# A change to a kernel

A Trainium2 kernel in raw Bass. Each change is traced through the code before it is run; then its result is given, and at the end why.

## The inputs

From the reference program:

~~~python
D_MODEL = 1024
BATCH = 1
SEQ = 256
DEPTH = 1
MIX_WIDTH = D_MODEL
RWKV_WIDTH = MIX_WIDTH // 2
POOL_WIDTH = MIX_WIDTH - RWKV_WIDTH
HEAD_SIZE = 64
N_HEADS = RWKV_WIDTH // HEAD_SIZE
D_DECAY_LORA = max(32, int(round(1.8 * RWKV_WIDTH ** 0.5 / 32)) * 32)
D_AAA_LORA = max(32, int(round(1.8 * RWKV_WIDTH ** 0.5 / 32)) * 32)
D_GATE_LORA = max(32, int(round(0.6 * RWKV_WIDTH ** 0.8 / 32)) * 32)
POOL_WINDOWS = (2, 4, 8, 16)
N_POOL_GROUPS = len(POOL_WINDOWS)
POOL_GROUP = POOL_WIDTH // N_POOL_GROUPS
D_FF = 256 * ((8 * D_MODEL // 3 + 255) // 256)
SPLIT_SIZES = (RWKV_WIDTH, RWKV_WIDTH, RWKV_WIDTH, D_DECAY_LORA, D_AAA_LORA, D_GATE_LORA, POOL_WIDTH)
RWKV_COLS = sum(SPLIT_SIZES[:6])
IN_COLS = sum(SPLIT_SIZES)
RMS_EPS = 1e-6
GN_EPS = 64e-5
L2_EPS = 1e-12
MIX_WIDTH_2 = D_MODEL
HEAD_DIM = 64
SWA_Q_HEADS = 8
SWA_KV_HEADS = 2
SWA_GROUP = SWA_Q_HEADS // SWA_KV_HEADS
WINDOW = 128
BLOCK = 128
DIFF_HEADS = 4
DIFF_VDIM = 2 * HEAD_DIM
Q_BLOCK = 128
def setup_inputs(seed=0):
    out = dict(first_inputs(seed))
    for name, value in second_inputs(seed + 1).items():
        if name != "x":
            out[name + "_2"] = value
    return out
def setup_inputs(seed=0):
    import zlib
    import numpy as np
    out = dict(_drawn_inputs(seed))
    spreads = {}
    factors = {'w_lora_up': 5.965,
     'a0': 3.165,
     'ln_b': 2.758,
     'g_mix_2': 3.094,
     'sinks_2': 8.0,
     'g_diff_2': 5.406,
     'g_cross_2': 8.0,
     'g_mem_2': 8.0,
     'g_mlp_2': 9.703,
     'g_final_2': 7.953}
    for name, (base, spread) in spreads.items():
        noise = np.random.default_rng([zlib.crc32(name.encode()), seed]).standard_normal(out[name].shape)
        drawn = base * np.exp(spread * noise) if base else spread * noise
        out[name] = __import__('jax').numpy.asarray(drawn.astype(out[name].dtype))
    for name, factor in factors.items():
        out[name] = (out[name] * factor).astype(out[name].dtype)
    return out
~~~

## The kernel

This version passes the check below. Parts that the changes do not touch are left out, as marked.

~~~python
import math
from contextlib import ExitStack
import numpy as np
import concourse.bass as bass
from concourse import mybir
F32 = mybir.dt.float32
F32R = mybir.dt.float32r
I32 = mybir.dt.int32
ALU = mybir.AluOpType
ACT = mybir.ActivationFunctionType
AX_X = mybir.AxisListType.X
P = 128
D = 1024
T = 256
NT = T // P
KC = D // P
# ... lines 17 to 19 left out
FC = FF // P
# ... lines 21 to 24 left out
WINDOWS = (2, 4, 8, 16)
PAD = max(WINDOWS)
RMS_EPS = 1e-6
NORM_EPS = 1e-5
GN_EPS = 64e-5
# ... lines 30 to 36 stand in the diff
LEAD = 4
B_FFN1 = 0
B_WIN = B_FFN1 + 3 * FC
N_WIN = 18
B_WOUT = B_WIN + N_WIN
B_FFN2 = B_WOUT + KC
B_CKV = B_FFN2 + 3 * FC
N_CKV = 2 * KC
B_WIN2 = B_CKV + N_CKV
N_WIN2 = 18
B_WOUT2 = B_WIN2 + N_WIN2
# ... lines 48 to 61 left out
CONST_COLS = {}
# ... lines 63 to 67 left out
    CONST_COLS[_name] = (_at, _n)
    _at += _n
N_CONST = _at
# ... lines 71 to 102 left out
def build(nc, t, out):
    ctx = ExitStack()
    with ctx:
# ... lines 106 to 110 left out
        X = sb("X", [P, NT, D])
        XT = sb("XT", [P, KC, 2 * T], F32R)
        H = sb("H", [P, 3, 2 * T], F32R)
        CON = sb("CON", [P, N_CONST])
# ... lines 115 to 118 left out
        SMALL = sb("SMALL", [P, 512])
        AN = 24 * 1024
        arena = sb("arena", [P, AN])
        PS = [ctx.enter_context(nc.psum_tensor(f"ps{i}", [P, 512], F32)) for i in range(8)]
        def ar(off, *shape):
            n = int(np.prod(shape))
            assert off + n <= AN, (off, shape)
            v = arena[:, off:off + n]
            if len(shape) == 2:
                v = v.rearrange("p (a b) -> p a b", a=shape[0])
            return v
        def con(name, rows=P):
            a, n = CONST_COLS[name]
            return CON[0:rows, a:a + n]
# ... lines 133 to 135 left out
        ident = con("ident")
# ... lines 137 to 144 left out
        SS, MS, RR = SMALL[:, 328:330], SMALL[:, 332:334], SMALL[:, 334:336]
        RFAC = SMALL[:, 380:382]
        RMEM = SMALL[:, 382:384]
# ... lines 148 to 181 left out
        OMK = SMALL[:, 360:360 + NF]
# ... lines 183 to 205 left out
        QKV = ar(0, N_WIN2, T)
        KSW = ar(4608, T)
        RC, RSN = ar(4864, T), ar(5632, T)
        RT = ar(5120, 2, T)
        VT2 = ar(5888, NT, 640)
        SC = ar(7168, 12, 512)
        POSI, POSF, ANG = (ar(9216 + 256 * k, T) for k in range(3))
        RA = [ar(9984 + 256 * k, T) for k in range(4)]
        PTS = ar(13312, 9, 512)
        NMX, SUM, REC, ESK = (ar(17920 + 48 * k, 48) for k in range(4))
        ODJ = ar(0, D)
        ODS = ar(18112, 8)
        ODR = ar(18120, 8)
        ODN = ar(18432, NT, RW)
        LAMV = SMALL[:, 0:320].rearrange("p (a b) -> p a b", a=5)
        SNK = SMALL[:, 320:328]
        NSNK = SMALL[:, 364:372]
        WARM = SMALL[:, 376:377]
        LDOT = SMALL[:, 340:342]
        LEXP = SMALL[:, 342:344]
        NLAM = SMALL[:, 344:345]
        GD8 = SMALL[:, 345:346]
# ... lines 228 to 233 stand in the diff
        CQ = ar(0, KC, T)
        CSC = ar(2048, 4, 512)
        CPT = ar(4096, 4, 512)
        CNM, CSUM, CREC = (ar(6144 + 8 * k, 8) for k in range(3))
        def sems(names):
            return [ctx.enter_context(nc.semaphore(n)) for n in names.split()]
        unit_used, quarter_used, hi_ready, lo_ready = \
            sems("unit_used quarter_used hi_ready lo_ready")
        const_in, table_in, rows_zero, rows_in, first_in, warm_set, mem_in, small_in, gain_in, pos_in = \
            sems("const_in table_in rows_zero rows_in first_in warm_set mem_in small_in gain_in pos_in")
        out_done, = sems("out_done")
        vec_tp, vec_ready, ss, rms, xn, tp, xt_hi = \
            sems("vec_tp vec_ready ss rms xn tp xt_hi")
        xt_ready, x_upd, rrb_mm, rrb_ready, fac_ready = \
            sems("xt_ready x_upd rrb_mm rrb_ready fac_ready")
        g_low, g_raw, g_sum, silu, u_low, u_sum, h_val, h_hi, h_ready = \
            sems("g_low g_raw g_sum silu u_low u_sum h_val h_hi h_ready")
        r_low, r_sum, r_hi, r_ready = \
            sems("r_low r_sum r_hi r_ready")
        w_zero, w_sum, w_lerp, w_mix, lora_act, lora_mm, sw_done, sa_done, cc_ready, k2_ready, pr_ready = \
            sems("w_zero w_sum w_lerp w_mix lora_act lora_mm sw_done sa_done cc_ready k2_ready pr_ready")
        sg_done, sq_ready, ssq_mm, ec_ready, dec_done, kk_ready, bp_ready = \
            sems("sg_done sq_ready ssq_mm ec_ready dec_done kk_ready bp_ready")
        bp_mm, bon_done, tok_mm, tok_ev, nrm_inv, nrm_mm, omk_ready, ec_base = \
            sems("bp_mm bon_done tok_mm tok_ev nrm_inv nrm_mm omk_ready ec_base")
        lk_mm, y_first, x1_mm, x1_ev, mm_mm, mm_ev, mm_ready, t_mm, t_ev, xy_mm, xy_ev, yf_ev, yf_zero = \
            sems("lk_mm y_first x1_mm x1_ev mm_mm mm_ev mm_ready t_mm t_ev xy_mm xy_ev yf_ev yf_zero")
        k2_raw, k2_strict, l_strict, nrm_set, nrm_turn = \
            sems("k2_raw k2_strict l_strict nrm_set nrm_turn")
        t6_mm, t6_ev, y12_mm, y12_ev, s_r_mm, s_r_ev, s_u_mm, s_u_ev, s_y_mm, s_y_ev, s_s_mm, s_s_ev = \
            sems("t6_mm t6_ev y12_mm y12_ev s_r_mm s_r_ev s_u_mm s_u_ev s_y_mm s_y_ev s_s_mm s_s_ev")
        mean_mm, gd_ready, var_mm, gn_inv, gn_mm, gn_std, bias_ready, gain_ready, y_val, y_hi, yt_ready = \
# ... lines 266 to 279 stand in the diff
        block = ctx.enter_context(nc.Block())
        def bc(ap, n):
            return ap.rearrange("p (a b) -> p a b", a=1).broadcast_to([P, n, ap.shape[-1]])
        class Count:
            def __init__(self):
                self.n = 0
            def next(self):
                self.n += 1
                return 1
        RMS_NORMS = (0, 1, 2, 4)
        NTP = {"ffn1": 0, "mix": 1, "ffn2": 2, "mem": 3, "mix2": 4, "cross": 5, "mlp": 6}
        UPD = {"mix": 1, "ffn2": 2, "mix2": 4, "cross": 5, "mlp": 6}
        RRB_N = {"ffn1": 1, "mix": 2, "ffn2": 3, "mem": 4, "mix2": 5}
        JOBS = [("swa", 1, [0, 2]), ("swa", 1, [4, 6]), ("swa", 1, [1, 3]), ("swa", 1, [5, 7]),
                ("swa", 0, [0, 2, 4, 6]), ("swa", 0, [1, 3, 5, 7]),
                ("diff", 1, [0, 2]), ("diff", 1, [1, 3]), ("diff", 1, [4, 6]), ("diff", 1, [5, 7]),
                ("diff", 0, [0, 2, 4, 6]), ("diff", 0, [1, 3, 5, 7])]
        BLOCKS = [[(j, m, kb) for m in range(2) for kb in range(2)] for j in range(4)] + \
                 [[(j, m, 0) for m in range(4)] for j in (4, 5)] + \
# ... lines 299 to 304 stand in the diff
        F_ORDER = (0, 2, 1, 3)
        TOP, BOTTOM = slice(0, 64), slice(64, 128)
        ORDER = list(range(6, 12)) + list(range(6))
        GROUPS = [6, 7, 8, 0, 1, 2, 3, 4, 5]
        BLOCK_AT = {b: (g, i) for g, bs in enumerate(BLOCKS) for i, b in enumerate(bs)}
        @block.sync
        def _(sp):
            def load(n, dn, src):
                if n >= RAW:
                    sp.wait_ge(lo_ready, n - RAW + 1 + dn)
                dst = raw[:, n % RAW, :]
                if len(src.shape) == 3:
                    dst = dst.rearrange("p (c n) -> p c n", c=src.shape[1])
                sp.dma_start(dst, src).then_inc(raw_full[n % RAW], 16)
# ... lines 319 to 321 left out
            def rows(name):
                return t[name][0].rearrange("(j p) n -> p j n", p=P)
# ... lines 324 to 349 left out
            for i, c in enumerate(WIN_COLS):
                load(B_WIN + i, 0, cols("w_in", c))
            for i, c in enumerate((4, 5, 6, 7, 0, 1, 2, 3)):
                load(B_WOUT + i, 0, rows("w_out")[:, c:c + 1, :])
            load_ffn(B_FFN2, "ffn2", False)
            sp.wait_ge(x_upd, 4 * 2)
            sp.dma_start(GFIN, t["final_norm"].rearrange("(a n) -> a n", a=1).broadcast_to([P,
                D])).then_inc(gain_in, 16)
            sp.dma_start(MEMX, t["mem_2"][0].rearrange("(a p) n -> p a n", p=P)).then_inc(mem_in, 16)
            for i in range(N_CKV):
# ... lines 360 to 367 stand in the diff
                load(B_CO + c, 0, rows("w_co_2")[:, c:c + 1, :])
            load(B_MLP, 0, cols("w_up_2", 0))
            up, down = cols("w_up_2"), rows("w_down_2")
            with sp.Fori(0, 10) as i:
                for k in range(3):
                    load(B_MLP + 1 + 2 * k, i * 6, up[:, :, bass.ds(i * (3 * P) + (k + 1) * P, P)])
                    load(B_MLP + 2 + 2 * k, i * 6, down[:, bass.ds(i * 3 + k, 1), :])
            load(B_MLP + 61, 0, cols("w_up_2", 31 * P))
            load(B_MLP + 62, 0, down[:, 30:31, :])
            load(B_MLP + 63, 0, down[:, 31:32, :])
            sp.wait_ge(x_upd, 4 * 5)
            sp.dma_start(GFIN, t["g_final_2"].rearrange("(a n) -> a n", a=1).broadcast_to([P,
                D])).then_inc(gain_in, 16)
# ... lines 381 to 385 left out
        def _(pe):
            def mm(o, st, mv, start=True, stop=True):
                return pe.matmul(o, st, mv, start=start, stop=stop, skip_group_check=True)
            def a_unit(n, dn, bank, after=None):
                pe.wait_ge(lo_ready, n + 1 + dn)
                s = n % RING
                for c in range(KC):
                    if after and c % 2 == 0:
                        pe.wait_ge(xt_ready, 4 * NTP[after] + c // 2 + 1)
                    cs = slice(c * P, (c + 1) * P)
                    mm(bank[:, :], whi[:, s, cs], XT[:, c, :], start=(c == 0), stop=False)
                    last = mm(bank[:, 0:T], wlo[:, s, cs], XT[:, c, 0:T], start=False, stop=(c == KC - 1))
                last.then_inc(unit_used, 1)
            def a_unit_summed(n, bank, after=None):
                pe.wait_ge(lo_ready, n + 1)
                s = n % RING
                for c in range(KC):
                    if after and c % 2 == 0:
                        pe.wait_ge(xt_ready, 4 * NTP[after] + c // 2 + 1)
                    cs = slice(c * P, (c + 1) * P)
                    mm(bank[:, 0:T], whi[:, s, cs], XT[:, c, 0:T], start=(c == 0), stop=False)
                    mm(bank[:, 0:T], whi[:, s, cs], XT[:, c, T:2 * T], start=False, stop=False)
                    last = mm(bank[:, 0:T], wlo[:, s, cs], XT[:, c, 0:T], start=False, stop=(c == KC - 1))
                last.then_inc(unit_used, 1)
# ... lines 410 to 425 left out
            def b_unit(n, dn, act, start=False):
                for tt in range(NT):
                    b_half(n, dn, act, tt, start)
            def b_banks(n, act, tt, quarters):
# ... lines 430 to 433 left out
                for h in range(2):
                    ws = slice(512 * h, 512 * h + 512)
                    bank = PS[2 * tt + h]
# ... lines 437 to 442 left out
            def b_last(n, act):
                b_banks(n, act, 0, 2)
                b_banks(n, act, 1, 1).then_inc(unit_used, 1)
# ... lines 446 to 757 left out
            def attention():
# ... lines 759 to 767 left out
                for i in range(N_CKV):
                    if i == 2:
                        pe.wait_ge(x_upd, 4 * 3)
                    if i >= 4:
                        pe.wait_ge(c_sum, i - 3)
# ... lines 773 to 775 left out
                    if i == 8:
                        pe.wait_ge(rrb_ready, RRB_N["mem"])
                        row_scale(PS[6], RRB_N["mix2"])
                    if i - 1 == KC:
                        pe.wait_ge(rrb_ready, RRB_N["mix2"])
                    if i - 1 >= KC:
                        turn_value(i - 1)
# ... lines 783 to 819 stand in the diff
                        if kind == "swa":
# ... lines 821 to 860 stand in the diff
                        else:
# ... lines 862 to 894 stand in the diff
                    if i >= 4:
                        pe.wait_ge(c_sum, N_CKV + i - 3)
                    a_unit(B_CQ + i, 0, PS[C_BANKS[i % 4]], None if i else "cross")
                    if i == 0:
                        pe.wait_ge(x_upd, 4 * 5)
                for j in range(4):
                    n = j // 2
                    for m in range(2):
                        h = 2 * (j % 2) + m
                        pe.wait_ge(c_sum, N_CKV + 2 * h + 2)
# ... lines 905 to 907 left out
                    last.then_inc(sc_mm, 1)
                pe.wait_ge(c_sum, N_CKV + KC)
# ... lines 910 to 973 left out
        def _(act):
# ... lines 975 to 981 left out
            def split_to(n):
                while splits.n < min(n, N_UNITS):
                    split_hi(splits.n)
                    splits.next()
            def norm_sums(q, src, upd, tiles=range(NT)):
                if q and 0 in tiles:
                    act.activation(SMALL[:, 346 + q:347 + q], con("eps"), ACT.Sqrt)
                for tt in tiles:
# ... lines 990 to 997 left out
                    act.activation(MS[:, tt:tt + 1], SS[:, tt:tt + 1], ACT.Sqrt, scale=1.0 / D,
                                   bias=con("eps" if q in RMS_NORMS else "eps_block")).then_inc(rms, 1)
# ... lines 1000 to 1002 left out
            def norm_hi(name, gain):
                q = NTP[name]
                for b in range(4):
                    act.wait_ge(tp, 4 * q + b + 1)
                    for c in (2 * b, 2 * b + 1):
                        bank = PS[(MEM_BANKS if name == "mem" else T_BANKS)[b]]
                        ins = act.activation(XT[:, c, 0:T], bank[:, (c % 2) * T:(c % 2 + 1) * T], ACT.Copy,
                            scale=vec(gain, c))
# ... lines 1011 to 1071 left out
            def low(i, n, bank, dst, sem_low, sem_sum, base=0):
                split_to(n + LEAD + 1)
                act.wait_ge(unit_used, n + 1)
                if base + i >= 2:
                    act.wait_ge(sem_sum, base + i - 1)
                act.activation(dst[:, i % 2, :], bank[:, T:2 * T], ACT.Copy).then_inc(sem_low, 1)
            def mix():
# ... lines 1079 to 1163 left out
                def pooling(k):
                    act.wait_ge(pool_mm, k + 1)
                    for g in (2 * k, 2 * k + 1):
                        act.activation(XT[:, 4 + g, 0:T], PS[2 * k][:, (g % 2) * T:(g % 2 + 1) * T], ACT.Copy,
                                       scale=vec("pool_scale", g)).then_inc(pool_hi, 1)
# ... lines 1169 to 1215 left out
                def deviation(c):
                    act.wait_ge(var_mm, c + 1)
                    act.activation(GVR[0:8, c, :], PS[6 - 2 * c][0:8, 0:P], ACT.Sqrt, scale=1.0 / 64,
                                   bias=con("eps_group", 8)).then_inc(gn_std, 1)
                def upper(c):
                    act.wait_ge(y_val, c + 1)
                    act.activation(XT[:, 0:4, c * P:(c + 1) * P], YO[:, :, c * P:(c + 1) * P], ACT.Copy).then_inc(y_hi, 1)
                for c in range(NT):
# ... lines 1224 to 1226 left out
                    act.activation(RU[c][:, 1, :], PS[5][:, :], ACT.Copy).then_inc(s_u_ev, 1)
                    if c:
                        split_to(B_WOUT + RING + 1)
                        deviation(0)
                    outward(c)
                upper(0)
                split_to(B_WOUT + RING + 2)
                deviation(1)
                upper(1)
                for c in range(2, LEAD + 1 + KC - RING - 1):
# ... lines 1237 to 1242 stand in the diff
                        norm_sums(4, X, 3)
                    if i == 4:
                        norm_sums(5, X, 4)
                    if i == 8:
                        row_scale(RRB_ATT, PS[6], RRB_N["mix2"])
                    if i - 2 >= KC:
                        value(i - 2)
# ... lines 1250 to 1319 stand in the diff
            def value(i):
                k = i - KC
                act.wait_ge(ct_mm, k + 1)
                for tt in range(NT):
                    ins = act.activation(CVT[:, tt, k * P:(k + 1) * P], PS[6 + i % 2][:, tt * P:(tt + 1) * P], ACT.Copy,
                                         scale=RMEM[:, tt:tt + 1])
                ins.then_inc(ct_ev, 1)
            def cross():
# ... lines 1328 to 1334 left out
                for j in range(4):
                    act.wait_ge(sc_max, 12 + j + 1)
                    for m in range(2):
                        e, q = CSC[:, j, m * T:(m + 1) * T], 2 * j + m
                        ins = act.activation(e, PS[j][:, m * T:(m + 1) * T], ACT.Exp, scale=RQ16[:, j // 2:j // 2 + 1],
                                             bias=CNM[:, q:q + 1], accum_out=CSUM[:, q:q + 1])
# ... lines 1341 to 1409 left out
        def _(dve):
            own = Count()
            add, sub, mul, mx, mn = ALU.add, ALU.subtract, ALU.mult, ALU.max, ALU.min
# ... lines 1413 to 1419 left out
            def split_to(n):
                while splits.n < min(n, N_UNITS):
                    split_lo(splits.n)
                    splits.next()
# ... lines 1424 to 1448 left out
            def rest(c, ps, scale=None):
                hi = XT[:, c, 0:T].bitcast(F32)
                if scale is None:
                    return dve.tensor_tensor(XT[:, c, T:2 * T], ps, hi, sub)
                return dve.scalar_tensor_tensor(XT[:, c, T:2 * T], ps, scale, hi, mul, sub)
# ... lines 1454 to 1575 left out
            def mix():
# ... lines 1577 to 1689 left out
                def strict(n):
# ... lines 1691 to 1705 left out
                    for rows in (TOP, BOTTOM):
                        y = XY[rows, f, T:2 * T].rearrange("p (h c s) -> p h c s", h=2, c=2)
                        mask = CON[rows, a:a + 64].rearrange("p (a b c) -> p a b c", a=1, b=1).broadcast_to([64, 2, 2, 64])
# ... lines 1709 to 1718 left out
                def strict_keys(n):
                    f = F_ORDER[n]
                    dve.wait_ge(k2_raw, n + 1)
                    mask = con("lt").rearrange("p (a b c) -> p a b c", a=1, b=1).broadcast_to([P, 2, 2, P])
# ... lines 1723 to 1818 left out
            def attention():
                norm_scale(3, nth=RRB_N["mem"], rr=RMEM)
                dve.wait_ge(gain_in, 16)
                for i in range(N_CKV):
# ... lines 1823 to 1825 left out
                    if k >= 2:
                        dve.wait_ge(ct_mm, k - 1)
                    dve.tensor_tensor(CK[:, i, :] if k < 0 else CTM[:, i % 2, :], PS[Q_BANKS[i % 4]][:, 0:T],
                        CLOW[:, i % 2, :], add).then_inc(c_sum, 1)
                    if k < 0:
                        if i == 0:
                            dve.wait_ge(rrb_ready, RRB_N["mem"])
                        dve.wait_ge(c_sum, i + 1)
                        dve.tensor_tensor(CK[:, i, :], CK[:, i, :], RRB_MEM, mul).then_inc(own_dve, own.next())
                    if i in (1, 3):
                        norm_in_place(4, [i // 2])
                    if i == 5:
                        norm_scale(5, nth=RRB_N["mix2"])
# ... lines 1839 to 1911 stand in the diff
                    if kind == "diff" and j % 2:
                        dve.reciprocal(REC[:, q], SUM[:, q]).then_inc(own_dve, own.next())
                        dve.wait_ge(own_dve, own.n)
# ... lines 1915 to 1938 stand in the diff
            def cross():
                norm_lo("cross", "g_cross_2")
                split_to(B_CQ + LEAD)
                for i in range(KC):
                    split_to(B_CQ + i + LEAD + 1)
                    dve.wait_ge(c_low, N_CKV + i + 1)
                    dve.tensor_tensor(CQ[:, i, :], PS[C_BANKS[i % 4]][:, 0:T], CLOW[:, i % 2, :],
                        add).then_inc(c_sum, 1)
                    if i == 2:
                        norm_scale(6)
                        dve.tensor_scalar(RQ16, RR, 1.0 / 16, None, mul).then_inc(own_dve, own.next())
                        dve.wait_ge(own_dve, own.n)
                split_to(B_CO + RING)
                def maxima(j):
                    dve.wait_ge(sc_mm, 12 + j + 1)
                    q = slice(2 * j, 2 * j + 2)
                    dve.tensor_reduce(CNM[:, q], PS[j][:, :].rearrange("p (m k) -> p m k", m=2), AX_X,
                                      mx).then_inc(own_dve, own.next())
                    dve.wait_ge(own_dve, own.n)
                    dve.tensor_scalar(CNM[:, q], CNM[:, q], RQ16[:, j // 2:j // 2 + 1], -1.0, mul, mul).then_inc(sc_max, 1)
# ... lines 1959 to 2096 left out
~~~

## The check

Each version is built for the chip and then run in the instruction-level simulator with its race detector on. The run must end, and the outputs must be finite and agree with the reference within bounds. A version can fail by a data race, a semaphore race, a deadlock, NaN or inf, wrong values, a read of memory that it has not written, or a refusal by the build. The simulator fills memory that was never written with NaN and refuses most reads of bytes that still belong to an earlier tile. The race detector takes semaphore waits and drains, with what follows from them, as order. Queue order serves between TensorE's matmuls and transposes, except in the row-tile case below; on another engine it does not order a compute instruction's write after an earlier compute instruction's read, whatever the distance. It also counts as data races, when nothing orders them, two engines on one PSUM bank and 32-partition quadrant, reads included; two matmuls from different row tiles of one tiling mode into one bank and quadrant; and two Pool instructions in which different Q7 cores both read or both write the same 16 partitions, the cores being counted from each operand's start partition. A wait on an engine's compute instruction covers its earlier compute instructions. Most reads of SBUF or PSUM bytes last written under another tensor's name are refused, padding included.

## Change 1, to the kernel above

~~~diff
--- before.py
+++ after.py
@@ -30,7 +30,7 @@
 L2_EPS = 1e-12
 LN_DECAY = -math.exp(-0.5)
 LAM_INIT = 0.8 - 0.6
-NEG = -1e30
+NEG = -float(2 ** 100)
 UNIT = 1024
 RAW = 3
 RING = 6
@@ -228,6 +228,7 @@
         CK = ar(19456, KC, T)
         CVT = ar(21504, NT, D)
         CLOW = ar(23552, 2, T)
+        SWP = CLOW
         CTM = ar(24064, 2, T)
         RRB_MEM = ar(18432, T)
         RRB_ATT = ar(18688, T)
@@ -266,14 +267,14 @@
             sems("mean_mm gd_ready var_mm gn_inv gn_mm gn_std bias_ready gain_ready y_val y_hi yt_ready")
         pooled, pool_mm, pool_hi = \
             sems("pooled pool_mm pool_hi")
-        rope_arg, rope_tab, lam_arg, lam_exp, q_low, q_sum, rope_mm, rope_done = \
-            sems("rope_arg rope_tab lam_arg lam_exp q_low q_sum rope_mm rope_done")
+        rope_arg, rope_tab, lam_arg, lam_exp, q_swap, q_sum, ksw_ready, rope_done = \
+            sems("rope_arg rope_tab lam_arg lam_exp q_swap q_sum ksw_ready rope_done")
         vt_mm, vt_ev, sc_mm, sc_sum, sc_max, sc_exp, p_ready, pt_mm = \
             sems("vt_mm vt_ev sc_mm sc_sum sc_max sc_exp p_ready pt_mm")
         pt_ev, pv_mm, o_hi, rec_ready, cp_ready, od_ss, od_std, od_norm, odt_mm = \
             sems("pt_ev pv_mm o_hi rec_ready cp_ready od_ss od_std od_norm odt_mm")
-        c_low, c_sum, ct_mm, ct_ev = \
-            sems("c_low c_sum ct_mm ct_ev")
+        c_low, c_sum, ct_mm, ct_ev, mask_set = \
+            sems("c_low c_sum ct_mm ct_ev mask_set")
         own_dve, = sems("own_dve")
         x_in = [ctx.enter_context(nc.semaphore(f"x_in{i}")) for i in range(NT)]
         raw_full = [ctx.enter_context(nc.semaphore(f"raw_full{i}")) for i in range(RAW)]
@@ -299,6 +300,10 @@
                  [[(j, m, kb) for m in range(2) for kb in range(2)] for j in (6, 8)] + \
                  [[(10, m, 0) for m in range(4)]]
         W_BANKS, Q_BANKS, C_BANKS = (4, 5, 2, 3), (4, 5, 0, 1), (4, 5, 6, 7)
+        VALUES = (5, 14, 15, 16, 17)
+        OUT2_ROWS = (4, 5, 6, 7, 0, 1, 2, 3)
+        TURN_BANKS = (4, 5, 6, 5, 6, 7, 4, 7, 4)
+        QUADRANTS = [slice(32 * k, 32 * k + 32) for k in range(4)]
         N_MIXED = NF + NT
         MEM_BANKS, T_BANKS = (4, 6, 5, 7), (4, 5, 6, 7)
         PAIRS = ((0, 2), (1, 3))
@@ -360,8 +365,8 @@
                 load(B_CKV + i, 0, cols("w_ckv_2", i * P))
             for i in range(N_WIN2):
                 load(B_WIN2 + i, 0, cols("w_in_2", i * P))
-            for c in range(KC):
-                load(B_WOUT2 + c, 0, rows("w_out_2")[:, c:c + 1, :])
+            for i, c in enumerate(OUT2_ROWS):
+                load(B_WOUT2 + i, 0, rows("w_out_2")[:, c:c + 1, :])
             for i in range(KC):
                 load(B_CQ + i, 0, cols("w_cq_2", i * P))
             for c in range(KC):
@@ -783,37 +788,11 @@
                 turn_value(N_CKV - 1)
                 pe.wait_ge(ct_ev, KC)
                 norm_t("mix2")
-                n_rope = n_vt = 0
-                for i in range(N_WIN2 + 1):
-                    if i < N_WIN2:
-                        if i >= 4:
-                            pe.wait_ge(q_sum, i - 3)
-                        a_unit(B_WIN2 + i, 0, PS[Q_BANKS[i % 4]], None if i else "mix2")
-                    k = i - 1
-                    if k < 0:
-                        continue
-                    pe.wait_ge(q_sum, k + 1)
-                    if k == 5 or k >= 14:
-                        if n_vt >= 2:
-                            pe.wait_ge(vt_ev, n_vt - 1)
-                        for tt in range(NT):
-                            last = pe.transpose(PS[7 - 4 * (n_vt % 2)][:, tt * P:(tt + 1) * P], QKV[:, k, tt * P:(tt + 1) * P], ident)
-                        last.then_inc(vt_mm, 1)
-                        n_vt += 1
-                    else:
-                        if n_rope >= 2:
-                            pe.wait_ge(rope_done, n_rope - 1)
-                        mm(PS[6 - 4 * (n_rope % 2)][:, 0:T], con("swap32"), QKV[:, k, :]).then_inc(rope_mm, 1)
-                        n_rope += 1
-                pe.wait_ge(rope_done, n_rope)
-                mm(PS[6][:, 0:T], con("swap64"), QKV[:, 4, :]).then_inc(rope_mm, 1)
-                pe.wait_ge(rope_done, n_rope + 1)
-                pe.wait_ge(vt_ev, 5)
                 def scores(k):
                     j = ORDER[k]
                     kind, n, maps = JOBS[j]
                     if k >= 4:
-                        pe.wait_ge(sc_sum, k - 3)
+                        pe.wait_ge(sc_exp, k - 3)
                     nk = (n + 1) * P
                     for m, h in enumerate(maps):
                         hp = slice(64 * (h % 2), 64 * (h % 2) + 64)
@@ -821,40 +800,80 @@
                             q, kt = QKV[hp, h // 2, n * P:(n + 1) * P], (QKV[hp, 4, 0:nk] if h // 4 == h % 2 else KSW[hp, 0:nk])
                         else:
                             q, kt = QKV[hp, 6 + h // 2, n * P:(n + 1) * P], QKV[hp, 10 + h // 2, 0:nk]
-                        last = mm(PS[k % 4][:, m * nk:(m + 1) * nk], q, kt)
-                    last.then_inc(sc_mm, 1)
+                        mm(PS[k % 4][:, m * nk:(m + 1) * nk], q, kt, stop=False)
+                    whole = PS[k % 4][:, :].rearrange("p (m k) -> p m k", k=nk)
+                    if n and kind == "swa":
+                        mask = bc(H[:, 0, P:3 * P], len(maps))
+                    else:
+                        whole, mask = whole[:, :, nk - P:nk], bc(H[:, 0, 2 * P:3 * P], len(maps))
+                    if k == 0:
+                        pe.wait_ge(mask_set, 2)
+                    mm(whole, H[:, 0, 0:P], mask, start=False).then_inc(sc_mm, 1)
+                n_vt = 0
+                for i in range(N_WIN2 + 1):
+                    if i < N_WIN2:
+                        if i >= 4:
+                            pe.wait_ge(q_sum, i - 3)
+                        a_unit_summed(B_WIN2 + i, PS[C_BANKS[i % 4]], None if i else "mix2")
+                    if i - 1 in VALUES:
+                        k = i - 1
+                        pe.wait_ge(q_sum, k + 1)
+                        if n_vt >= 2:
+                            pe.wait_ge(vt_ev, n_vt - 1)
+                        for tt in range(NT):
+                            last = pe.transpose(PS[2 + n_vt % 2][:, tt * P:(tt + 1) * P], QKV[:, k, tt * P:(tt + 1) * P], ident)
+                        last.then_inc(vt_mm, 1)
+                        n_vt += 1
+                    if i == 15:
+                        pe.wait_ge(rope_done, 13)
+                        scores(0)
+                    if i == 16:
+                        scores(1)
+                pe.wait_ge(vt_ev, 5)
+                pe.wait_ge(ksw_ready, 1)
                 def turn(k):
                     g = GROUPS[k]
                     last_job = max(j for j, m, kb in BLOCKS[g])
                     if last_job >= 6:
                         last_job += 1
                     pe.wait_ge(p_ready, ORDER.index(last_job) + 1)
-                    if k >= 4:
-                        pe.wait_ge(pt_ev, k - 3)
+                    if k in (3, 4):
+                        pe.wait_ge(pt_ev, k - 1)
+                    elif k in (5, 6):
+                        pe.wait_ge(od_norm, k - 4)
+                    elif k in (7, 8):
+                        pe.wait_ge(pt_ev, k - 1)
                     for i, (j, m, kb) in enumerate(BLOCKS[g]):
                         nk = (JOBS[j][1] + 1) * P
                         both = (j, j + 1) if j >= 6 else (j,)
                         for x in both:
-                            last = mm(PS[4 + k % 4][:, i * P:(i + 1) * P],
+                            last = mm(PS[TURN_BANKS[k]][:, i * P:(i + 1) * P],
                                       SC[:, x, m * nk + kb * P:m * nk + (kb + 1) * P], turner(x, m),
                                       start=(x == j), stop=(x == both[-1]))
                     last.then_inc(pt_mm, 1)
                 def pt(j, m, kb):
                     g, i = BLOCK_AT[(j, m, kb)]
                     return PTS[:, g, i * P:(i + 1) * P]
-                for k in range(9):
+                def output(i, start=False):
+                    c = OUT2_ROWS[i]
+                    pe.wait_ge(yt_ready, N_MIXED + (4 if i < 4 else i + 1))
+                    if i < KC - 1:
+                        b_unit(B_WOUT2 + i, 0, XT[:, c, :], start=start)
+                    else:
+                        b_last(B_WOUT2 + i, XT[:, c, :])
+                for k in range(2, 6):
                     scores(k)
-                for k in range(3):
-                    turn(k)
-                for k in range(9, 12):
-                    scores(k)
-                for k in range(3, 5):
-                    turn(k)
-                pe.wait_ge(sc_sum, 12)
+                turn(0)
+                scores(6)
+                scores(7)
+                turn(1)
+                scores(8)
+                scores(9)
+                turn(2)
                 pe.wait_ge(pt_ev, 3)
                 for n in range(NT):
                     for h in range(4):
-                        o = PS[2 + n][:, h * P:(h + 1) * P]
+                        o = PS[(7, 4)[n]][:, h * P:(h + 1) * P]
                         vs = slice(P + h * P, P + (h + 1) * P)
                         if n == 0:
                             last = mm(o, pt(10, h, 0), VT2[:, 0, vs])
@@ -862,33 +881,39 @@
                             mm(o, pt(6 + 2 * (h // 2), h % 2, 0), VT2[:, 0, vs], stop=False)
                             last = mm(o, pt(6 + 2 * (h // 2), h % 2, 1), VT2[:, 1, vs], start=False)
                     last.then_inc(pv_mm, 1)
-                for k in range(5, 9):
-                    turn(k)
+                scores(10)
+                scores(11)
+                turn(3)
+                turn(4)
+                for b in range(2):
+                    pe.wait_ge(pt_ev, 4 + b)
+                    for n in range(NT):
+                        pe.wait_ge(od_norm, n + 1)
+                        for h in (2 * b, 2 * b + 1):
+                            last = pe.transpose(PS[5 + b][:, (h % 2) * T + n * P:(h % 2) * T + (n + 1) * P],
+                                                ODN[:, n, h * P:(h + 1) * P], ident)
+                    last.then_inc(odt_mm, 1)
+                turn(5)
+                turn(6)
+                pe.wait_ge(sc_exp, 12)
+                output(0, start=True)
+                turn(7)
+                output(1)
+                turn(8)
+                output(2)
                 pe.wait_ge(pt_ev, 9)
                 for h in range(8):
                     hp = slice(64 * (h % 2), 64 * (h % 2) + 64)
                     c, kv = h // 2, slice(64 * (h // 4), 64 * (h // 4) + 64)
-                    o = PS[c // 2][hp, (c % 2) * T:(c % 2 + 1) * T]
+                    o = PS[5 + c // 2][hp, (c % 2) * T:(c % 2 + 1) * T]
                     j, m = 2 * (h % 2) + h // 4, (h // 2) % 2
                     mm(o[:, 0:P], VT2[:, 0, kv], pt(4 + h % 2, h // 2, 0))
                     mm(o[:, P:T], VT2[:, 0, kv], pt(j, m, 0), stop=False)
                     last = mm(o[:, P:T], VT2[:, 1, kv], pt(j, m, 1), start=False)
                     if h % 4 == 3:
                         last.then_inc(pv_mm, 1)
-                for n in range(NT):
-                    pe.wait_ge(od_norm, n + 1)
-                for b in range(2):
-                    for h in (2 * b, 2 * b + 1):
-                        for n in range(NT):
-                            last = pe.transpose(PS[4 + b][:, (h % 2) * T + n * P:(h % 2) * T + (n + 1) * P],
-                                                ODN[:, n, h * P:(h + 1) * P], ident)
-                    last.then_inc(odt_mm, 1)
-                for c in range(KC):
-                    pe.wait_ge(yt_ready, N_MIXED + max(4, c + 1))
-                    if c < KC - 1:
-                        b_unit(B_WOUT2 + c, 0, XT[:, c, :], start=(c == 0))
-                    else:
-                        b_last(B_WOUT2 + c, XT[:, c, :])
+                for i in range(3, KC):
+                    output(i)
             def cross():
                 norm_t("cross")
                 for i in range(KC):
@@ -1237,6 +1262,10 @@
                     split_to(B_WOUT + RING + c + 1)
             def attention():
                 row_scale(RRB_MEM, PS[6], RRB_N["mem"])
+                a = CONST_COLS["prev"][0]
+                act.wait_ge(unit_used, B_CKV)
+                act.activation(H[:, 0, 0:P], ident, ACT.Copy).then_inc(mask_set, 1)
+                act.activation(H[:, 0, P:3 * P], CON[:, a:a + 2 * P], ACT.Copy).then_inc(mask_set, 1)
                 for i in range(N_CKV):
                     low(i, B_CKV + i, PS[Q_BANKS[i % 4]], CLOW, c_low, c_sum)
                     if i == 1:
@@ -1250,70 +1279,91 @@
                 for i in (N_CKV - 2, N_CKV - 1):
                     value(i)
                 norm_hi("mix2", "g_mix_2")
-                n_vt = 0
-                for i in range(N_WIN2 + 1):
-                    if i < N_WIN2:
-                        low(i, B_WIN2 + i, PS[Q_BANKS[i % 4]], CLOW, q_low, q_sum)
-                    if i == 1:
-                        act.wait_ge(lam_arg, 1)
-                        act.activation(LEXP, LDOT, ACT.Exp).then_inc(lam_exp, 1)
-                    k = i - 1
-                    if k == 5 or k >= 14:
-                        act.wait_ge(vt_mm, n_vt + 1)
-                        for tt in range(NT):
-                            ins = act.activation(VT2[:, tt, n_vt * P:(n_vt + 1) * P],
-                                                 PS[7 - 4 * (n_vt % 2)][:, tt * P:(tt + 1) * P], ACT.Copy,
-                                                 scale=RR[:, tt:tt + 1])
-                        ins.then_inc(vt_ev, 1)
-                        n_vt += 1
-                split_to(B_WOUT2 + RING)
                 def exponents(k):
                     j = ORDER[k]
                     kind, n, maps = JOBS[j]
                     act.wait_ge(sc_max, k + 1)
                     nk = (n + 1) * P
                     for m in range(len(maps)):
-                        e = SC[:, j, m * nk:(m + 1) * nk]
-                        q = 4 * j + m
-                        done = m == len(maps) - 1 and kind == "diff"
-                        ins = act.activation(e, e, ACT.Exp, bias=NMX[:, q:q + 1], accum_out=SUM[:, q:q + 1])
-                        if done:
-                            ins.then_inc(sc_exp, 1)
+                        e, q = SC[:, j, m * nk:(m + 1) * nk], 4 * j + m
+                        sums = SUM[:, q:q + 1] if n else None
+                        ins = act.activation(e, PS[k % 4][:, m * nk:(m + 1) * nk], ACT.Exp, scale=0.125,
+                                             bias=NMX[:, q:q + 1], accum_out=sums)
+                    if kind == "diff":
+                        ins.then_inc(sc_exp, 1)
                     if kind == "swa":
                         q = slice(4 * j, 4 * j + len(maps))
                         act.activation(ESK[:, q], ESK[:, q], ACT.Exp).then_inc(sc_exp, 1)
+                n_vt = n_rope = 0
+                for i in range(N_WIN2 + 1):
+                    if i < N_WIN2:
+                        split_to(B_WIN2 + i + LEAD + 1)
+                        if i not in VALUES:
+                            act.wait_ge(unit_used, B_WIN2 + i + 1)
+                            if n_rope >= 2:
+                                act.wait_ge(rope_done, n_rope - 1)
+                            for a, b in ((0, 1), (1, 0), (2, 3), (3, 2)):
+                                ins = act.activation(SWP[QUADRANTS[a], n_rope % 2, :],
+                                                     PS[C_BANKS[i % 4]][QUADRANTS[b], 0:T], ACT.Copy)
+                            ins.then_inc(q_swap, 1)
+                            n_rope += 1
+                    if i == 1:
+                        act.wait_ge(lam_arg, 1)
+                        act.activation(LEXP, LDOT, ACT.Exp).then_inc(lam_exp, 1)
+                    if i - 1 in VALUES:
+                        act.wait_ge(vt_mm, n_vt + 1)
+                        for tt in range(NT):
+                            ins = act.activation(VT2[:, tt, n_vt * P:(n_vt + 1) * P],
+                                                 PS[2 + n_vt % 2][:, tt * P:(tt + 1) * P], ACT.Copy,
+                                                 scale=RR[:, tt:tt + 1])
+                        ins.then_inc(vt_ev, 1)
+                        n_vt += 1
+                    if i == 7:
+                        act.wait_ge(rope_done, 5)
+                        act.activation(KSW[TOP, :], QKV[BOTTOM, 4, :], ACT.Copy)
+                        act.activation(KSW[BOTTOM, :], QKV[TOP, 4, :], ACT.Copy).then_inc(ksw_ready, 1)
+                    if i == 17:
+                        exponents(0)
                 def turned(k):
                     act.wait_ge(pt_mm, k + 1)
-                    act.activation(PTS[:, GROUPS[k], :], PS[4 + k % 4][:, :], ACT.Copy).then_inc(pt_ev, 1)
-                for k in range(9):
+                    act.activation(PTS[:, GROUPS[k], :], PS[TURN_BANKS[k]][:, :], ACT.Copy).then_inc(pt_ev, 1)
+                for k in range(1, 4):
                     exponents(k)
-                for k in range(3):
-                    turned(k)
-                for k in range(9, 12):
-                    exponents(k)
-                for k in range(3, 5):
-                    turned(k)
+                turned(0)
+                exponents(4)
+                exponents(5)
+                turned(1)
+                exponents(6)
+                exponents(7)
+                turned(2)
+                exponents(8)
                 for n in range(NT):
                     act.wait_ge(pv_mm, 1 + n)
                     for h in range(4):
-                        ins = act.activation(ODJ[:, (4 * n + h) * P:(4 * n + h + 1) * P], PS[2 + n][:,
-                            h * P:(h + 1) * P], ACT.Square, accum_out=ODS[:, 4 * n + h:4 * n + h + 1])
+                        ins = act.activation(ODJ[:, (4 * n + h) * P:(4 * n + h + 1) * P],
+                                             PS[(7, 4)[n]][:, h * P:(h + 1) * P], ACT.Square,
+                                             accum_out=ODS[:, 4 * n + h:4 * n + h + 1])
                         if h == 3:
                             ins.then_inc(od_ss, 1)
+                for k in range(9, 12):
+                    exponents(k)
+                act.wait_ge(od_ss, 2)
+                act.activation(ODS, ODS, ACT.Sqrt, scale=1.0 / P, bias=con("eps_block")).then_inc(od_std, 1)
+                turned(3)
+                turned(4)
+                for h in range(4):
+                    act.wait_ge(odt_mm, h // 2 + 1)
+                    ins = act.activation(XT[:, 4 + h, 0:T], PS[5 + h // 2][:, (h % 2) * T:(h % 2 + 1) * T], ACT.Copy,
+                        scale=GD8)
+                    if h % 2:
+                        ins.then_inc(o_hi, 1)
                 for k in range(5, 9):
                     turned(k)
-                act.wait_ge(od_ss, 2)
-                act.activation(ODS, ODS, ACT.Sqrt, scale=1.0 / P, bias=con("eps_block")).then_inc(od_std, 1)
+                split_to(B_WOUT2 + RING)
                 for c in range(4):
                     act.wait_ge(pv_mm, 2 + c // 2 + 1)
-                    ins = act.activation(XT[:, c, 0:T], PS[c // 2][:, (c % 2) * T:(c % 2 + 1) * T], ACT.Copy)
+                    ins = act.activation(XT[:, c, 0:T], PS[5 + c // 2][:, (c % 2) * T:(c % 2 + 1) * T], ACT.Copy)
                     if c % 2:
-                        ins.then_inc(o_hi, 1)
-                for h in range(4):
-                    act.wait_ge(odt_mm, h // 2 + 1)
-                    ins = act.activation(XT[:, 4 + h, 0:T], PS[4 + h // 2][:, (h % 2) * T:(h % 2 + 1) * T], ACT.Copy,
-                        scale=GD8)
-                    if h % 2:
                         ins.then_inc(o_hi, 1)
                 for c in range(KC - 1):
                     split_to(B_WOUT2 + c + LEAD + 1)
@@ -1839,73 +1889,37 @@
                 norm_lo("mix2", "g_mix_2")
                 dve.wait_ge(rrb_ready, RRB_N["mix2"])
                 dve.wait_ge(lam_arg, 1)
-                n_rope = 0
-                for i in range(N_WIN2 + 1):
-                    if i < N_WIN2:
-                        split_to(B_WIN2 + i + LEAD + 1)
-                        dve.wait_ge(q_low, i + 1)
-                        dve.tensor_tensor(QKV[:, i, :], PS[Q_BANKS[i % 4]][:, 0:T], CLOW[:, i % 2, :],
-                            add).then_inc(q_sum, 1)
-                    k = i - 1
-                    if k >= 0 and k != 5 and k < 14:
-                        if n_rope == 0:
-                            dve.wait_ge(rope_tab, 2)
-                            dve.tensor_tensor(RC, RC, RRB_ATT, mul).then_inc(own_dve, own.next())
-                            dve.tensor_tensor(RSN, RSN, RRB_ATT, mul).then_inc(own_dve, own.next())
-                            dve.wait_ge(lam_exp, 1)
-                            dve.tensor_tensor(NLAM, LEXP[:, 1:2], LEXP[:, 0:1], sub).then_inc(own_dve,
-                                own.next())
-                            dve.wait_ge(own_dve, own.n)
-                            dve.tensor_scalar(NLAM, NLAM, -LAM_INIT, None, add).then_inc(own_dve, own.next())
-                        dve.wait_ge(rope_mm, n_rope + 1)
-                        dve.wait_ge(q_sum, k + 1)
-                        if n_rope:
-                            dve.wait_ge(rope_done, n_rope)
-                        dve.tensor_tensor(RT[:, 0, :], QKV[:, k, :], RC, mul).then_inc(own_dve, own.next())
-                        dve.tensor_tensor(RT[:, 1, :], PS[6 - 4 * (n_rope % 2)][:, 0:T], RSN, mul).then_inc(own_dve, own.next())
-                        dve.wait_ge(own_dve, own.n)
-                        dve.tensor_tensor(QKV[:, k, :], RT[:, 0, :], RT[:, 1, :], add).then_inc(rope_done, 1)
-                        n_rope += 1
-                dve.wait_ge(rope_mm, n_rope + 1)
-                dve.tensor_copy(KSW, PS[6][:, 0:T]).then_inc(rope_done, 1)
-                split_to(B_WOUT2 + RING)
                 dve.tensor_scalar(NSNK, SNK, -1.0, None, mul).then_inc(own_dve, own.next())
+                dve.wait_ge(rope_tab, 2)
+                dve.tensor_tensor(RC, RC, RRB_ATT, mul).then_inc(own_dve, own.next())
+                dve.tensor_tensor(RSN, RSN, RRB_ATT, mul).then_inc(own_dve, own.next())
                 def maxima(k):
                     j = ORDER[k]
                     kind, n, maps = JOBS[j]
                     nk, m = (n + 1) * P, len(maps)
                     q = slice(4 * j, 4 * j + m)
                     dve.wait_ge(sc_mm, k + 1)
-                    s = SC[:, j, :].rearrange("p (m k) -> p m k", m=m)
-                    ps = PS[k % 4][:, :].rearrange("p (m k) -> p m k", m=m)
-                    if n and kind == "swa":
-                        a = CONST_COLS["prev"][0]
-                        dve.scalar_tensor_tensor(s, ps, 0.125, bc(CON[:, a:a + 2 * P], m), mul,
-                            add).then_inc(sc_sum, 1)
-                    elif n:
-                        dve.tensor_scalar(s[:, :, 0:P], ps[:, :, 0:P], 0.125, None, mul).then_inc(own_dve,
-                            own.next())
-                        dve.scalar_tensor_tensor(s[:, :, P:], ps[:, :, P:], 0.125, bc(con("diag"), m), mul,
-                            add).then_inc(sc_sum, 1)
-                    else:
-                        dve.scalar_tensor_tensor(s, ps, 0.125, bc(con("diag"), m), mul, add).then_inc(sc_sum, 1)
-                    dve.wait_ge(sc_sum, k + 1)
+                    dve.tensor_reduce(NMX[:, q], PS[k % 4][:, :].rearrange("p (m k) -> p m k", m=m), AX_X,
+                                      mx).then_inc(own_dve, own.next())
                     dve.wait_ge(own_dve, own.n)
                     if kind == "swa":
-                        dve.tensor_reduce(NMX[:, q], s, AX_X, mx, negate=True).then_inc(own_dve, own.next())
-                        dve.wait_ge(own_dve, own.n)
                         h = slice(maps[0], maps[-1] + 1, 2)
-                        dve.tensor_tensor(NMX[:, q], NMX[:, q], NSNK[:, h], mn).then_inc(own_dve, own.next())
+                        dve.scalar_tensor_tensor(NMX[:, q], NMX[:, q], -0.125, NSNK[:, h], mul, mn).then_inc(own_dve,
+                            own.next())
                         dve.wait_ge(own_dve, own.n)
                         dve.tensor_tensor(ESK[:, q], SNK[:, h], NMX[:, q], add).then_inc(sc_max, 1)
                     else:
-                        dve.tensor_reduce(NMX[:, q], s, AX_X, mx, negate=True).then_inc(sc_max, 1)
+                        dve.tensor_scalar(NMX[:, q], NMX[:, q], -0.125, None, mul).then_inc(sc_max, 1)
                 def invert_sums(k):
                     j = ORDER[k]
                     kind, n, maps = JOBS[j]
                     m = len(maps)
                     q = slice(4 * j, 4 * j + m)
                     dve.wait_ge(sc_exp, k + 1)
+                    if n == 0:
+                        dve.tensor_reduce(SUM[:, q], SC[:, j, :].rearrange("p (m k) -> p m k", m=m), AX_X,
+                                          add).then_inc(own_dve, own.next())
+                        dve.wait_ge(own_dve, own.n)
                     if kind == "swa":
                         dve.tensor_tensor(SUM[:, q], SUM[:, q], ESK[:, q], add).then_inc(own_dve, own.next())
                         dve.wait_ge(own_dve, own.n)
@@ -1915,24 +1929,50 @@
                         dve.tensor_scalar(REC[:, q], REC[:, q], NLAM, None, mul).then_inc(rec_ready, 1)
                     else:
                         dve.reciprocal(REC[:, q], SUM[:, q]).then_inc(rec_ready, 1)
-                for k in range(12):
+                n_rope = 0
+                for i in range(N_WIN2):
+                    split_to(B_WIN2 + i + LEAD + 1)
+                    bank = PS[C_BANKS[i % 4]]
+                    if i in VALUES:
+                        dve.wait_ge(unit_used, B_WIN2 + i + 1)
+                        dve.tensor_copy(QKV[:, i, :], bank[:, 0:T]).then_inc(q_sum, 1)
+                    else:
+                        dve.wait_ge(q_swap, n_rope + 1)
+                        dve.wait_ge(own_dve, own.n)
+                        if n_rope:
+                            dve.wait_ge(rope_done, n_rope)
+                        dve.tensor_tensor(RT[:, 0, :], bank[:, 0:T], RC, mul).then_inc(q_sum, 1)
+                        dve.tensor_tensor(RT[:, 1, :], SWP[:, n_rope % 2, :], RSN, mul).then_inc(own_dve, own.next())
+                        dve.wait_ge(q_sum, i + 1)
+                        dve.wait_ge(own_dve, own.n)
+                        dve.tensor_tensor(QKV[:, i, :], RT[:, 0, :], RT[:, 1, :], add).then_inc(rope_done, 1)
+                        n_rope += 1
+                    if i == 2:
+                        dve.wait_ge(lam_exp, 1)
+                        dve.tensor_tensor(NLAM, LEXP[:, 1:2], LEXP[:, 0:1], sub).then_inc(own_dve, own.next())
+                        dve.wait_ge(own_dve, own.n)
+                        dve.tensor_scalar(NLAM, NLAM, -LAM_INIT, None, add).then_inc(own_dve, own.next())
+                    if i >= 16:
+                        maxima(i - 16)
+                invert_sums(0)
+                for k in range(2, 12):
                     maxima(k)
-                    if k:
-                        invert_sums(k - 1)
+                    invert_sums(k - 1)
                 invert_sums(11)
                 dve.wait_ge(od_std, 1)
                 dve.reciprocal(ODR, ODS).then_inc(own_dve, own.next())
                 dve.wait_ge(own_dve, own.n)
                 for n in range(NT):
                     dve.tensor_tensor(ODN[:, n, :].rearrange("p (a b) -> p a b", a=4),
-                                      PS[2 + n][:, :].rearrange("p (a b) -> p a b", a=4),
+                                      PS[(7, 4)[n]][:, :].rearrange("p (a b) -> p a b", a=4),
                                       each(ODR[:, 4 * n:4 * n + 4]), mul).then_inc(od_norm, 1)
+                for h in range(4):
+                    dve.wait_ge(o_hi, h // 2 + 1)
+                    rest(4 + h, PS[5 + h // 2][:, (h % 2) * T:(h % 2 + 1) * T], GD8).then_inc(yt_ready, 1)
+                split_to(B_WOUT2 + RING)
                 for c in range(4):
-                    dve.wait_ge(o_hi, c // 2 + 1)
-                    rest(c, PS[c // 2][:, (c % 2) * T:(c % 2 + 1) * T]).then_inc(yt_ready, 1)
-                for h in range(4):
-                    dve.wait_ge(o_hi, 2 + h // 2 + 1)
-                    rest(4 + h, PS[4 + h // 2][:, (h % 2) * T:(h % 2 + 1) * T], GD8).then_inc(yt_ready, 1)
+                    dve.wait_ge(o_hi, 2 + c // 2 + 1)
+                    rest(c, PS[5 + c // 2][:, (c % 2) * T:(c % 2 + 1) * T]).then_inc(yt_ready, 1)
                 for c in range(KC - 1):
                     split_to(B_WOUT2 + c + LEAD + 1)
                 update_x(4, B_WOUT2 + KC)
~~~

### Trace

1. The diff, hunk by hunk.
- NEG becomes -2^100.
- SWP names CLOW (23552..24063).
- Semaphores: q_swap, ksw_ready and mask_set arrive; q_low and rope_mm go.
- New constants: VALUES, OUT2_ROWS, TURN_BANKS, QUADRANTS.
- Sync: w_out_2 rows are loaded in OUT2_ROWS order.
- PE: q/k/v units use a_unit_summed in banks 4..7. Scores gain a mask matmul from H. Scores, turns, PV, transposes and output are interleaved anew.
- ACT: writes the mask to H, swaps quadrants into SWP, builds KSW, and exponentiates straight from PSUM. Its squares into ODJ now stand before exponents(9..11).
- DVE: rope from PSUM and SWP, maxima from PSUM, sums for n == 0, and o/rest halves reordered.

2. NEG and the mask operands. -2^100 is a power of two, so float32r holds it exactly, and 0 times it is 0. `act.wait_ge(unit_used, B_CKV)` puts the H writes after every FFN2 unit. PE reads them after `pe.wait_ge(mask_set, 2)`. H is F32R and is written under that dtype. The operands have their writer and order.

3. The rope loop. Unit 0 goes to bank 4. ACT waits unit_used and copies four 32-partition blocks to SWP slot 0, then q_swap = 1. DVE reads the bank after q_swap 1, so ACT and DVE never share it at once. Slot reuse at n_rope = 2 waits rope_done 1. Unit 4 waits q_sum 1, whose DVE instruction follows ACT's read through q_swap. Unit 5 is a value: ACT does not touch its bank, and DVE copies it after unit_used. Last rope unit 13: n_rope = 12, so rope_done reaches 13, which is what `pe.wait_ge(rope_done, 13)` asks. SWP's old contents as CLOW were read before c_sum 16, ahead of these units on PE. No conflict here.

4. Could the early scores lock up? PE at i = 15 issues unit 15, transposes value 14 (q_sum 15), then scores(0) into bank 0. DVE at i = 16 waits unit 16, then maxima(0) on sc_mm 1. ACT at i = 17 runs exponents(0) on sc_max 1, which DVE gave one trip earlier. Later, scores(6) waits sc_exp 3 and scores(9) waits sc_exp 6. ACT has done exponents(4) and (5) before `turned(1)`, so both are met. scores(10) and (11) need sc_exp 7 and 8, done before `turned(2)`. That chain advances.

5. Banks of turns. Turn 0 in bank 4 follows q_sum 18, waited for by the last value transpose. PV uses 7 and 4 after pt_ev 3. Turn 3 in 5 waits pt_ev 2; turn 4 in 6 waits pt_ev 3. Turns 5 and 6 wait od_norm 1 and 2 before banks 7 and 4. The swa outputs go to 5 and 6 after output(0) waited `N_MIXED + 4`, when DVE's rest reads are done. output(0) writes banks 0..3 after sc_exp 12. Units B_WOUT2+0..3 are split by the i = 17 trip, so outputs 0..2 have weights. All of these close.

6. Does the mask matmul add to every map's scores? For k = 0, j = 6, n = 1, maps = [0, 2], nk = 256. Map 0: `mm(PS[k % 4][:, m * nk:(m + 1) * nk], q, kt, stop=False)` writes columns 0..255 with start=True. Map 1 does the same to 256..511, also with start=True. The Trainium skill's PSUM page says such a matmul clears the written bits of the whole 2 KiB bank on the quadrants it writes, so columns 0..255 are left clear. Then `mm(whole, H[:, 0, 0:P], mask, start=False)` covers 128..255 and 384..511. On 384..511 it adds. On 128..255 it overwrites the scores with the mask: 0 where allowed. With n = 0, maps 0..2 of four are lost; with swa n = 1, all of map 0. The softmax there becomes flat, finite but wrong. This is a value fault, visible only when outputs are compared.

7. Buffers whose users moved: ODJ. `ODJ = ar(0, D)` covers arena columns 0..1023. `QKV = ar(0, N_WIN2, T)` puts chunks 0..3, the swa queries, at exactly 0..1023. ACT writes ODJ[:, (4n+h)*P ...] in the squares, waiting only `act.wait_ge(pv_mm, 1 + n)`. Who still reads chunks 0..3 then? ORDER gives k = 10 → j = 4 and k = 11 → j = 5, both swa with n = 0, reading `QKV[hp, h // 2, n * P:(n + 1) * P]`: columns 0..127, 256..383, 512..639, 768..895. Formerly both scores came before PV on PE, so pv_mm covered them. Now PE issues PV with `last.then_inc(pv_mm, 1)` and only afterwards scores(10) and scores(11).

8. Does anything else order them? ACT before the squares waits through sc_max 9 (exponents(8)), pt_mm 3 and pv_mm 1. All of these come from PE work before scores(10). In the other direction, scores(10) waits sc_exp 7 and scores(11) waits sc_exp 8, both raised before the squares on ACT. Neither covers a square, and a wait on exponents does not cover later ACT work. For n = 0 the squares write columns 0..511 while scores(10) reads 0..127 and 256..383. n = 1 writes 512..1023 against 512..639 and 768..895. Nothing orders the two engines. This is a data race on SBUF, and with an unlucky order the query data is overwritten too.

9. Other places. KSW: the copies wait rope_done 5 (unit 4 is the fifth rope), and PE waits ksw_ready before scores(6). SC region: j = 6 at 10240 overlaps the rope scratch, but rope_tab is waited for by DVE before any sc_max. The n == 0 sums are reduced after sc_exp; the Pool lines are left out. Output rows 4..7 then 0..3 match loads and XT chunks.

10. Weighing. Two faults stand. The cleared written bits give wrong finite values, seen at the end. The ODJ squares against scores(10) and (11) have no semaphore path on any schedule, and the race detector meets that during the run. The forecast is a data race, with wrong values as the runner-up.

Verdict before the run: it fails with a data race (chance of passing: 3 in 100).

### Result

The version failed with a data race.

~~~text
RaceCondition: Single-core race (core 0)
WRITE(arena) without proper synchronization with prior op READ(arena) which is PE instruction #4090, but this WRITE is only synchronized with PE instructions through #4081.
Prior Instruction I-3385 :  PE Matmult wait:S[sc_exp]>=7 out=[dt.float32@ps2_set:[[512, 128], [1, 128]]] in=[dt.float32@arena_set+1024:[[24576, 64], [1, 128]], dt.float32@arena_set:[[24576, 64], [1, 128]]] start_tensor_calc=True stop_tensor_calc=False tile_size=(64, 128) tile_position=(0, 0) 
Current Instruction I-5335 : ACT Activation wait:S[pv_mm]>=1 out=[dt.float32@arena_set:[[24576, 128], [1, 128]], dt.float32@arena_set+18112:[[24576, 128], [1, 1]]] in=[dt.float32@ps7_set:[[512, 128], [1, 128]], 0, 1, 0] func=ActivationFunctionType.Square 
~~~

## Trying a fix

Steps 7 and 8 hold: I-5335 squares into ODJ after `pv_mm` 1, covering PE through #4081, while #4090, scores(10) (`sc_exp` 7), still reads queries there. Both last scores must precede PV. Step 6's bank-wide clear also needs each map's mask added before the next start.

~~~diff
--- before.py
+++ after.py
@@ -802,12 +802,10 @@
                             q, kt = QKV[hp, 6 + h // 2, n * P:(n + 1) * P], QKV[hp, 10 + h // 2, 0:nk]
                         mm(PS[k % 4][:, m * nk:(m + 1) * nk], q, kt, stop=False)
-                    whole = PS[k % 4][:, :].rearrange("p (m k) -> p m k", k=nk)
-                    if n and kind == "swa":
-                        mask = bc(H[:, 0, P:3 * P], len(maps))
-                    else:
-                        whole, mask = whole[:, :, nk - P:nk], bc(H[:, 0, 2 * P:3 * P], len(maps))
-                    if k == 0:
-                        pe.wait_ge(mask_set, 2)
-                    mm(whole, H[:, 0, 0:P], mask, start=False).then_inc(sc_mm, 1)
+                        if k == 0 and m == 0:
+                            pe.wait_ge(mask_set, 2)
+                        w = 2 * P if n and kind == "swa" else P
+                        last = mm(PS[k % 4][:, (m + 1) * nk - w:(m + 1) * nk], H[:, 0, 0:P],
+                                  H[:, 0, 3 * P - w:3 * P], start=False)
+                    last.then_inc(sc_mm, 1)
                 n_vt = 0
                 for i in range(N_WIN2 + 1):
@@ -871,4 +869,6 @@
                 scores(9)
                 turn(2)
+                scores(10)
+                scores(11)
                 pe.wait_ge(pt_ev, 3)
                 for n in range(NT):
@@ -882,6 +882,4 @@
                             last = mm(o, pt(6 + 2 * (h // 2), h % 2, 1), VT2[:, 1, vs], start=False)
                     last.then_inc(pv_mm, 1)
-                scores(10)
-                scores(11)
                 turn(3)
                 turn(4)
~~~

Both last scores now precede PV, so `pv_mm` covers their reads. Their waits, `sc_exp` 7 and 8, are met by exponents(6) and (7), which ACT runs before `turned(2)`, so no cycle appears. Each mask matmul follows its own start, so no later clear reaches an open sum, and `sc_mm` still rises once per job. The risk left is a value fault in the new rope or mask path that the race hid. Chance of passing: 80 in 100.

The patched version passed the check.

The run confirms that the patch passes the check; it was not run on a chip. It cures the race but gives up placing `scores(10)` and `scores(11)` behind PV, and the one mask matmul per job. "Both last scores must precede PV" is false: ODJ over QKV chunks 6..9, read by k = 0..5, would also do. Nor does step 6's clear need each mask before the next start: start=True on map 0 alone would do. No run tested that hunk alone.

## Why change 1 failed

The deciding rule, from the message and the Trainium skill's overview: engines are ordered only by semaphores. Before the change PE issued all twelve `scores` ahead of the first PV product, so `pv_mm` covered every query read. A chip would be exposed too: a square landing first would replace queries that `scores(10)` or `scores(11)` still needs.

The trace in hindsight. Steps 7 and 8 decided it, and they hold. Step 9 left the Pool lines open as unprinted; the patched version passes with them unchanged. The failing run stopped at the race, before its outputs were compared, so it did not show step 6's second fault. By the PSUM page it stands in the failing code. The patched version does not have it: there each map's mask is added before the next map's start.

To carry over. When matmuls are moved behind the increment that another engine waits on, list every buffer that engine then writes, scratch outputs included, and check whether the moved matmuls still read those columns with no other semaphore path that orders the two.
